# A change to a kernel

A Trainium2 kernel in Tile for eight cores. Each change is traced through the code before it is run; then its result is given, and at the end why.

## The inputs

From the reference program:

~~~python
D_MODEL = 1024
BATCH = 1
SEQ = 2048
DEPTH = 1
GRID_W = 64
HEAD_DIM = 64
ATTN_WIDTH = D_MODEL // 2
N_HEADS = ATTN_WIDTH // HEAD_DIM
N_KV_HEADS = max(1, N_HEADS // 4)
KV_WIDTH = N_KV_HEADS * HEAD_DIM
CONV_CH = D_MODEL - ATTN_WIDTH
CONV_GROUPS = 8
CONV_GROUP_DIM = CONV_CH // CONV_GROUPS
MIX_WIDTH = ATTN_WIDTH + CONV_CH
IN_COLS = ATTN_WIDTH + 2 * KV_WIDTH + 2 * CONV_CH
CONV_WIDTH = 31
FFN_CONV_WIDTH = 3
D_FF = (11 * D_MODEL // 4 + 127) // 128 * 128
ROPE_THETA = 10000.0
ROPE_FREQS = HEAD_DIM // 4
Q_BLOCK = 128
EPS = 1e-6
ALPHA = (2.0 * DEPTH) ** 0.25
BETA = (8.0 * DEPTH) ** -0.25
kernel_name = "hybrid_attn_conformer_convffn_deepnorm_adaln"
_first_inputs = setup_float32
_narrow_inputs = setup_float32
~~~

## The kernel

This version passes the check below. Lines that stand in the diff are not repeated here, as marked.

~~~python
# ... lines 1 to 3 stand in the diff
from concourse import libnrt, mybir
f32 = mybir.dt.float32
f32r = mybir.dt.float32r
bf = mybir.dt.bfloat16
AF = mybir.ActivationFunctionType
ALU = mybir.AluOpType
AX = mybir.AxisListType
PSUM = bass.MemoryType.PSUM
G8 = [list(range(8))]
EPS = 1e-6
ALPHA = 2.0 ** 0.25
def input_shard_spec():
    eight = ("core_a", "core_b", "hbm")
    return {"c": (None, eight), "w_ada": (None, eight, None)}
def _tables():
    s = 2048
    inv = (10000.0 ** (-np.arange(16, dtype=np.float32) / np.float32(16))).astype(np.float32)
    t = np.arange(s)
    ar = (t // 64).astype(np.float32)[:, None] * inv
    ac = (t % 64).astype(np.float32)[:, None] * inv
    ang = np.concatenate([ar, ar, ac, ac], 1)
    ang = np.concatenate([ang, ang], 1).T
    cs = np.stack([np.cos(ang), np.sin(ang)], 1).astype(np.float32)
    rt = np.zeros((128, 128), np.float32)
    for b in range(0, 128, 32):
        for d in range(16):
            rt[b + 16 + d, b + d] = -1.0
            rt[b + d, b + 16 + d] = 1.0
    bo = np.zeros((128, 128), np.float32)
    bo[:64, :64] = 1 / 64
    bo[64:, 64:] = 1 / 64
# ... lines 35 to 42 stand in the diff
    out = outs[0]
    PE, DVE, ACT, POOL, SP = nc.tensor, nc.vector, nc.scalar, nc.gpsimd, nc.sync
    pid = nc.partition_id()
    cs_np, const_np, mk_np = _tables()
    cs_d = nc.inline_tensor(cs_np)
    const_d = nc.inline_tensor(const_np)
# ... lines 49 to 65 stand in the diff
    e0 = E0.enter_context(tc.tile_pool(name="e0", bufs=1, side="right"))
    AT = ExitStack()
    at = AT.enter_context(tc.tile_pool(name="at", bufs=1))
    A_ = lambda shape, dt, name: at.tile(shape, dt, name=name)
# ... lines 70 to 144 stand in the diff
    DVE.tensor_scalar(se[:], se[:], 1.0, None, op0=ALU.add)
    sr = T([128, 1], f32, "sr")
    DVE.reciprocal(sr[:], se[:])
    sc = T([128, 1], f32, "sc")
    DVE.tensor_tensor(sc[:], cc_t[:], sr[:], op=ALU.mult)
    shl = T([128, 2], bf, "shl")
    DVE.tensor_copy(shl[:, 0:1], sc[:])
# ... lines 152 to 166 stand in the diff
        with tc.collective(replica_groups=G8, shared_outs=[allp[:]], sems=1) as cc:
# ... lines 168 to 277 stand in the diff
    with tc.collective(replica_groups=G8, shared_outs=[VA[:]], sems=1) as cc:
        cc.remote_dma_broadcast_einops(VA[:].rearrange("p r a b c -> p r (a b c)"),
                                       vown[:].rearrange("p a b c -> p (a b c)"),
                                       remote_sem=cc.sems[0], repeat="R p f -> S p R f")
# ... lines 282 to 369 stand in the diff
            cn = e3.tile([128, 256], bf, name="cn", tag="cn", bufs=2)
            DVE.tensor_tensor(cn[:], cen[:, g, :], rsb[:], op=ALU.mult)
            hn = e3.tile([128, 256], f32, name="hn", tag="hn", bufs=2)
# ... lines 373 to 466 stand in the diff
        cc.wait_inc(cc.sems[0], 16, acquire=[EG[:, 1:9, :]])
    DVE.tensor_copy(u2[:, :, 0], EG[:, bass.ds(pid, 1), 8:16].rearrange("p o f -> p (o f)"))
    DVE.tensor_copy(u2[:, :, 257], EG[:, bass.ds(pid + 2, 1), 0:8].rearrange("p o f -> p (o f)"))
    AT.close()
    E3.close()
    F = ExitStack()
    cpool = F.enter_context(tc.tile_pool(name="cp", bufs=1, side="right"))
    fs = F.enter_context(tc.tile_pool(name="fs", bufs=1))
    pf = F.enter_context(tc.tile_pool(name="ps2", bufs=1, space=PSUM))
# ... lines 476 to 481 stand in the diff
        for vg in range(2):
            SP.dma_start(out=wt[:, :, vg, :], in_=wup[:, :, vg * 2816 + ch * 256:vg * 2816 + ch * 256 + 256])
        for s in range(2):
            c = ch * 2 + s
            res = []
            for vg in (1, 0):
                pu = pf.tile([128, 512], f32, name="pu", tag="pu", bufs=4)
                for k in range(8):
                    PE.matmul(pu[:, 0:258], lhsT=wt[:, k, vg, s * 128:s * 128 + 128], rhs=u2[:, k, :], start=k == 0, stop=k == 7)
                ct = vg * 22 + c
                w = lambda i: fv[:, (i + 1) // 2, ((i + 1) % 2) * 44 + ct:((i + 1) % 2) * 44 + ct + 1]
                t = fs.tile([128, 256], f32, name="tc", tag="tc", bufs=4)
                ACT.activation(t[:], pu[:, 0:256], AF.Identity, bias=w(-1), scale=w(0))
                t2 = fs.tile([128, 256], f32, name="tc2", tag="tc2", bufs=4)
                DVE.scalar_tensor_tensor(t2[:], pu[:, 1:257], w(1), t[:], op0=ALU.mult, op1=ALU.add)
                t3 = fs.tile([128, 256], bf, name="tc3", tag="tc3", bufs=4)
                DVE.scalar_tensor_tensor(t3[:], pu[:, 2:258], w(2), t2[:], op0=ALU.mult, op1=ALU.add)
                res.append(t3)
# ... lines 500 to 526 stand in the diff
                r = arm.logical % 8
                base = arm.logical - r
                dst = libnrt.PhysicalAddress.from_phys(libnrt.logical_to_physical_core_id(base, arm.node_id_4),
                                                       node_id=arm.node_id_4)
                mask = libnrt.get_dma_mask_from_physical(arm.pa.phys, dst.phys)
                cc.remote_dma(C[:, r, :], zo[:], remote_sem=s, pid=dst.pnc, routing_id=dst.rid, dma_engine_mask=mask)
                if r == 0:
                    cc.wait_inc(s, 96, acquire=[C[:]])
        SP.dma_start(out=out[0].rearrange("(r t p) n -> t p r n", t=2, p=128)[qt], in_=C[:])
    CCS.close()
    F.close()
    E2.close()
    es.close()
~~~

## The check

Each version is built for the chip and then run in the instruction-level simulator with its race detector on. The run must end, and the outputs must be finite and agree with the reference within bounds. A version can fail by a data race, a semaphore race, a deadlock, NaN or inf, wrong values, a read of memory that it has not written, or a refusal by the build. The simulator fills memory that was never written with NaN and refuses most reads of bytes that still belong to an earlier tile. Tile gives a tile its slot at its first write; tiles of one tag take their slots in the order in which the code first writes them, while other ready work may be reordered; a deadlock over slots is found when the kernel is built.

## Change 1, to the kernel above

~~~diff
--- before.py
+++ after.py
@@ -1,3 +1,4 @@
+from contextlib import ExitStack
 import numpy as np
 import concourse.bass as bass
 import concourse.tile as tile
@@ -35,8 +36,8 @@
     mk = np.ones((8, 128, 2), np.float32)
     mk[0, :, 0] = 0
     mk[7, :, 1] = 0
-    consts = np.stack([np.eye(128, dtype=np.float32), rt, bo,
-                       np.full((128, 128), 1 / 512, np.float32), np.ones((128, 128), np.float32)], 1)
+    id32 = np.tile(np.eye(32, dtype=np.float32), (4, 1))
+    consts = np.concatenate([np.eye(128, dtype=np.float32), rt, bo, id32], 1)
     return np.ascontiguousarray(cs), np.ascontiguousarray(consts), mk
 def kernel(tc, ins, outs):
     nc = tc.nc
@@ -49,17 +50,17 @@
     mk_d = nc.inline_tensor(mk_np)
     x = ins["x"][0]
     w_in = ins["w_in"][0].rearrange("(k p) n -> p k n", p=128)
-    from contextlib import ExitStack
     es = ExitStack()
     pool = lambda name, **kw: es.enter_context(tc.tile_pool(name=name, **kw))
     P = pool("pers", bufs=1)
     WU = pool("wup", bufs=4)
     W = pool("work", bufs=2)
+    DR = es.enter_context(tc.tile_pool(name="dram", bufs=1, space=bass.MemoryType.DRAM))
     PS = ExitStack()
     ps = PS.enter_context(tc.tile_pool(name="ps1", bufs=1, space=PSUM))
     T = lambda shape, dt, name: P.tile(shape, dt, name=name)
-    def pa(name="pa", shape=(128, 512), dt=f32):
-        return ps.tile(list(shape), dt, name=name, tag="st", bufs=2)
+    def pb(name, shape=(128, 512), dt=f32):
+        return ps.tile(list(shape), dt, name=name, tag="b", bufs=3)
     E1 = ExitStack()
     e1 = E1.enter_context(tc.tile_pool(name="e1", bufs=1, side="right"))
     E0 = ExitStack()
@@ -70,75 +71,85 @@
     cc_t = T([128, 1], bf, "c_sb")
     SP.dma_start(out=cc_t[:], in_=ins["c"].rearrange("o p -> p o"))
     xo = T([128, 2, 1024], bf, "xo")
-    SP.dma_start(out=xo[:], in_=x[bass.ds(pid * 256, 256), :].rearrange("(t p) n -> p t n", p=128))
-    wada = e0.tile([128, 6144], bf, name="wada")
-    SP.dma_start(out=wada[:, 0:2048], in_=ins["w_ada"][0][:, 0:2048])
+    for t in range(2):
+        SP.dma_start(out=xo[:, t, :], in_=x[bass.ds(pid * 256 + t * 128, 128), :])
+    wada = e0.tile([128, 2048], bf, name="wada")
+    SP.dma_start(out=wada[:], in_=ins["w_ada"][0][:, 0:2048])
     xh = e0.tile([32, 1024], bf, name="xh")
-    ACT.dma_start(out=xh[0:16, :], in_=x[bass.ds(((pid + 7) % 8) * 256 + 240, 16), :])
-    ACT.dma_start(out=xh[16:32, :], in_=x[bass.ds(((pid + 1) % 8) * 256, 16), :])
-    cf = T([128, 5, 128], f32r, "cf")
-    POOL.dma_start(out=cf[:], in_=const_d[:, :, :])
-    ident, rotT, bones, ones512, ones = (cf[:, i, :] for i in range(5))
-    identb = T([128, 128], bf, "identb")
-    bonesb = T([128, 128], bf, "bonesb")
-    ones512b = T([128, 128], bf, "ones512b")
-    DVE.tensor_copy(identb[:], ident.bitcast(f32))
-    DVE.tensor_copy(ones512b[:], ones512.bitcast(f32))
-    DVE.tensor_copy(bonesb[:], bones.bitcast(f32))
-    wqk = e1.tile([128, 8, 640], f32r, name="wqk")
-    POOL.dma_start(out=wqk[:, :, 512:640], in_=w_in[:, :, 512:640])
-    for kv in range(2):
-        for j in range(4):
-            POOL.dma_start(out=wqk[:, :, j * 128 + kv * 64:j * 128 + kv * 64 + 64],
-                           in_=w_in[:, :, (kv * 4 + j) * 64:(kv * 4 + j) * 64 + 64])
+    SP.dma_start(out=xh[0:16, :], in_=x[bass.ds(((pid + 7) % 8) * 256 + 240, 16), :])
+    SP.dma_start(out=xh[16:32, :], in_=x[bass.ds(((pid + 1) % 8) * 256, 16), :])
+    cf = T([128, 416], f32r, "cf")
+    POOL.dma_start(out=cf[:], in_=const_d[:, :])
+    ident, rotT, bones, id32 = cf[:, 0:128], cf[:, 128:256], cf[:, 256:384], cf[:, 384:416]
+    wkv = e1.tile([128, 8, 256], bf, name="wkv")
+    SP.dma_start(out=wkv[:], in_=w_in[:, :, 512:768])
+    rows1 = e1.tile([128, 128], bf, name="rows1")
+    off = {"b_ada": 0, "q_norm_g": 48, "k_norm_g": 49}
+    SP.dma_start(out=rows1[0:48, :], in_=ins["b_ada"][0].rearrange("(r p) -> r p", p=128))
+    for n in ("q_norm_g", "k_norm_g"):
+        for kv in range(2):
+            SP.dma_start(out=rows1[off[n]:off[n] + 1, kv * 64:kv * 64 + 64], in_=ins[n][0:1, :])
     cs = A_([128, 2, 256], f32, "cs")
-    ACT.dma_start(out=cs[:], in_=cs_d[:, :, bass.ds(pid * 256, 256)])
+    SP.dma_start(out=cs[:], in_=cs_d[:, :, bass.ds(pid * 256, 256)])
     mk = T([128, 2], f32, "mk")
-    ACT.dma_start(out=mk[:], in_=mk_d[bass.ds(pid, 1), :, :].rearrange("o p f -> (o p) f"))
-    rows1 = e0.tile([128, 128], bf, name="rows1")
-    names = [("b_ada", 48), ("conv_dw_b", 4), ("conv_ln_g", 4), ("conv_ln_b", 4)]
-    off = {}
-    o = 0
-    for n, cnt in names:
+    SP.dma_start(out=mk[:], in_=mk_d[bass.ds(pid, 1), :, :].rearrange("o p f -> (o p) f"))
+    wqb = e1.tile([128, 8, 512], bf, name="wqb")
+    SP.dma_start(out=wqb[:], in_=w_in[:, :, 0:512])
+    o = 64
+    for n in ("conv_dw_b", "conv_ln_g", "conv_ln_b"):
         off[n] = o
-        ACT.dma_start(out=rows1[o:o + cnt, :], in_=ins[n][0].rearrange("(r p) -> r p", p=128))
-        o += cnt
+        SP.dma_start(out=rows1[o:o + 4, :].rearrange("r (c i) -> r c i", i=32),
+                     in_=ins[n][0].rearrange("(c r i) -> r c i", c=4, r=4))
+        o += 4
     off["attn_out_g"] = o
     for kv in range(2):
-        ACT.dma_start(out=rows1[o:o + 4, kv * 64:kv * 64 + 64], in_=ins["attn_out_g"][0, kv * 4:kv * 4 + 4, :])
+        SP.dma_start(out=rows1[o:o + 4, kv * 64:kv * 64 + 64], in_=ins["attn_out_g"][0, kv * 4:kv * 4 + 4, :])
     o += 4
     off["conv_out_g"] = o
-    ACT.dma_start(out=rows1[o:o + 4, :], in_=ins["conv_out_g"][0].rearrange("(r k) d -> r (k d)", k=2))
-    o += 4
-    for n in ("q_norm_g", "k_norm_g"):
-        off[n] = o
-        for kv in range(2):
-            ACT.dma_start(out=rows1[o:o + 1, kv * 64:kv * 64 + 64], in_=ins[n][0:1, :])
-        o += 1
-    nrow1 = o
-    rows2 = e0.tile([88, 2, 128], bf, name="rows2")
-    ACT.dma_start(out=rows2[0:44, 0, :], in_=ins["ffn_dw_b"][0].rearrange("(r p) -> r p", p=128))
-    for i, (a, b) in enumerate([(44, 0), (0, 1), (44, 1)]):
-        ACT.dma_start(out=rows2[a:a + 44, b, :], in_=ins["ffn_dw_w"][0, i, :].rearrange("(r p) -> r p", p=128))
-    cdw = e0.tile([31, 512], bf, name="cdw")
-    ACT.dma_start(out=cdw[:], in_=ins["conv_dw_w"][0])
-    SP.dma_start(out=wada[:, 2048:6144], in_=ins["w_ada"][0][:, 2048:6144])
-    wvg = e1.tile([128, 8, 1152], bf, name="wvg")
-    SP.dma_start(out=wvg[:, :, 0:128], in_=w_in[:, :, 640:768])
-    for i in range(2):
-        SP.dma_start(out=wvg[:, :, 128 + i * 512:640 + i * 512], in_=w_in[:, :, 768 + i * 512:1280 + i * 512])
-    gb = T([128, 4, 1024], bf, "gb")
-    for i, n in enumerate(("ln1_g", "ln1_b", "ln2_g", "ln2_b")):
-        SP.dma_start(out=gb[:, i, :], in_=ins[n][0].partition_broadcast(128))
+    SP.dma_start(out=rows1[o:o + 4, :], in_=ins["conv_out_g"][0].rearrange("(r k) d -> r (k d)", k=2))
+    nrow1 = o + 4
+    cdw = e1.tile([31, 512], bf, name="cdw")
+    SP.dma_start(out=cdw[:], in_=ins["conv_dw_w"][0])
+    wglu = e1.tile([128, 8, 1024], bf, name="wglu")
+    SP.dma_start(out=wglu[:, :, 0:512], in_=w_in[:, :, 768:1280])
+    SP.dma_start(out=wglu[:, :, 512:1024], in_=w_in[:, :, 1280:1792])
+    ACT.preload_act_table_set("natural_log_exp_and_others")
     epst = T([128, 1], f32, "epst")
     DVE.memset(epst[:], EPS)
     onet = T([128, 1], f32, "onet")
     DVE.memset(onet[:], 1.0)
     nhalf = T([128, 8], f32, "nhalf")
     POOL.memset(nhalf[:], -0.5)
+    ones512b = T([128, 128], bf, "ones512b")
+    DVE.memset(ones512b[:], 1 / 512)
+    vown = A_([128, 2, 2, 65], bf, "vown")
+    DVE.memset(vown[:, :, :, 64:65], 1.0)
+    mpad = A_([128, 2, 4, 65], f32r, "mpad")
+    DVE.memset(mpad[:].bitcast(f32), 0.0)
+    mB = A_([128, 2, 4], f32r, "mB")
+    KA = A_([128, 8, 256], f32r, "KA")
+    KB = A_([128, 8, 256], f32r, "KB")
+    POOL.memset(KA[64:128, :, :].bitcast(f32), 0.0)
+    POOL.memset(KA[64:65, :, :].bitcast(f32), -1.0)
+    POOL.memset(KB[0:64, :, :].bitcast(f32), 0.0)
+    POOL.memset(KB[0:1, :, :].bitcast(f32), -1.0)
     def rstd_small(dst, var, tmp, n=1, rows=128):
         DVE.tensor_scalar(tmp, var, EPS, None, op0=ALU.add)
         POOL.tensor_tensor(dst, tmp, nhalf[0:rows, 0:n], op=ALU.pow)
+    def stats_finish(st, rows=128):
+        mv = W.tile([128, 2], f32, name="mv")
+        DVE.bn_aggr(mv[0:rows, :], st[0:rows, :, :].rearrange("p a b -> p (a b)"))
+        ve = W.tile([128, 1], f32, name="ve")
+        rs = W.tile([128, 1], f32, name="rs")
+        rstd_small(rs[0:rows, :], mv[0:rows, 1:2], ve[0:rows, :], 1, rows)
+        nb = W.tile([128, 1], f32, name="nb")
+        DVE.scalar_tensor_tensor(nb[0:rows, :], mv[0:rows, 0:1], -1.0, rs[0:rows, :], op0=ALU.mult, op1=ALU.mult)
+        return mv, rs, nb
+    def ln_stats(src, rows=128):
+        st = W.tile([128, 2, 6], f32, name="st6")
+        for h in range(2):
+            DVE.bn_stats(st[0:rows, h, :], src[:, h * 512:h * 512 + 512])
+        return stats_finish(st, rows)
     se = T([128, 1], f32, "se")
     DVE.tensor_scalar(se[:], cc_t[:], -43.0, None, op0=ALU.max)
     ACT.activation(se[:], se[:], AF.Exp, scale=-1.0)
@@ -152,15 +163,12 @@
     DVE.tensor_tensor(shl[:, 1:2], sc[:], shl[:, 0:1], op=ALU.subtract)
     mod = T([128, 48], f32, "mod")
     vec = T([128, nrow1], f32, "vec")
-    pv = pa("pvec", (128, 128), bf)
-    PE.transpose(pv[:, 0:nrow1], rows1[0:nrow1, :], identb[0:nrow1, 0:nrow1])
-    DVE.tensor_copy(vec[:], pv[:, 0:nrow1])
-    for lo, hi in ((0, 16), (16, 48)):
+    identb = T([128, 128], bf, "identb")
+    def mod_stage(lo, hi, wsrc):
         n = hi - lo
-        pm = pa("pmod")
-        for m in range(lo, hi):
-            PE.matmul(pm[:, 2 * (m - lo):2 * (m - lo) + 2], lhsT=wada[:, m * 128:m * 128 + 128], rhs=shl[:],
-                      start=True, stop=True)
+        pm = pb("pmod")
+        for m in range(n):
+            PE.matmul(pm[:, 2 * m:2 * m + 2], lhsT=wsrc[:, m * 128:m * 128 + 128], rhs=shl[:], start=True, stop=True)
         part = T([128, n], f32, f"part{lo}")
         DVE.tensor_reduce(part[:], pm[:, 0:2 * n].rearrange("p (m t) -> p m t", t=2), axis=AX.X, op=ALU.add)
         allp = T([128, 8, n], f32, f"allp{lo}")
@@ -168,110 +176,83 @@
             cc.remote_dma_broadcast_einops(allp[:], part[:], remote_sem=cc.sems[0], repeat="R p f -> S p R f")
             cc.wait_inc(cc.sems[0], 16, acquire=[allp[:]])
         DVE.tensor_reduce(mod[:, lo:hi], allp[:].rearrange("p r m -> p m r"), axis=AX.X, op=ALU.add)
-        DVE.tensor_tensor(mod[:, lo:hi], mod[:, lo:hi], vec[:, off["b_ada"] + lo:off["b_ada"] + hi], op=ALU.add)
+        DVE.tensor_tensor(mod[:, lo:hi], mod[:, lo:hi], vec[:, lo:hi], op=ALU.add)
+    xn = e0.tile([128, 2, 1024], f32r, name="xn")
+    xhn = e0.tile([32, 1024], bf, name="xhn")
+    for t in range(2):
+        mv, rs, nb = ln_stats(xo[:, t, :])
+        ACT.activation(xn[:, t, :], xo[:, t, :], AF.Identity, bias=nb[:], scale=rs[:])
+    DVE.tensor_copy(identb[:], ident.bitcast(f32))
+    pv = pb("pvec", (128, 128), bf)
+    PE.transpose(pv[:, 0:50], rows1[0:50, :], identb[0:50, 0:50])
+    DVE.tensor_copy(vec[:, 0:50], pv[:, 0:50])
+    mod_stage(0, 16, wada)
+    mv, rs, nb = ln_stats(xh[:], 32)
+    DVE.tensor_scalar(xhn[:], xh[:], mv[0:32, 0:1], rs[0:32, :], op0=ALU.subtract, op1=ALU.mult)
     mod1 = T([128, 16], f32, "mod1")
     DVE.tensor_scalar(mod1[:, 0:8], mod[:, 8:16], 1.0, None, op0=ALU.add)
-    DVE.tensor_scalar(mod1[:, 8:16], mod[:, 32:40], 1.0, None, op0=ALU.add)
-    gate = T([128, 2, 1024], bf, "gate")
-    for gi in range(2):
-        for hf in range(2):
-            pg = pa("pgate")
-            for m in range(4):
-                dg = W.tile([128, 128], f32r, name="dg")
-                DVE.tensor_scalar(dg[:], ident.bitcast(f32),
-                                  mod[:, 16 + gi * 24 + hf * 4 + m:17 + gi * 24 + hf * 4 + m], None, op0=ALU.mult)
-                PE.matmul(pg[:, m * 128:m * 128 + 128], lhsT=ones, rhs=dg[:], start=True, stop=True)
-            ACT.copy(gate[:, gi, hf * 512:hf * 512 + 512], pg[:])
-    fv = T([128, 2, 88], f32, "fv")
-    for i in range(2):
-        pf = pa("pf", (128, 128), bf)
-        PE.transpose(pf[:, 0:88], rows2[:, i, :], identb[0:88, 0:88])
-        DVE.tensor_copy(fv[:, i, :], pf[:, 0:88])
-    cw = A_([128, 4, 31], bf, "cw")
-    for g in range(4):
-        pf = pa("pf", (128, 128), bf)
-        PE.transpose(pf[:, 0:31], cdw[:, g * 128:g * 128 + 128], identb[0:31, 0:31])
-        DVE.tensor_copy(cw[:, g, :], pf[:, 0:31])
-    def ln_stats(src, rows=128):
-        st = W.tile([128, 2, 6], f32, name="st6")
-        mv = W.tile([128, 2], f32, name="mv")
-        for h in range(2):
-            DVE.bn_stats(st[0:rows, h, :], src[:, h * 512:h * 512 + 512])
-        DVE.bn_aggr(mv[0:rows, :], st[0:rows, :, :].rearrange("p a b -> p (a b)"))
-        ve = W.tile([128, 1], f32, name="ve")
-        rs = W.tile([128, 1], f32, name="rs")
-        rstd_small(rs[0:rows, :], mv[0:rows, 1:2], ve[0:rows, :], 1, rows)
-        nb = W.tile([128, 1], f32, name="nb")
-        DVE.scalar_tensor_tensor(nb[0:rows, :], mv[0:rows, 0:1], -1.0, rs[0:rows, :], op0=ALU.mult, op1=ALU.mult)
-        return mv, rs, nb
-    xn = e0.tile([128, 3, 1024], f32r, name="xn")
-    POOL.memset(xn[:, 2, :].bitcast(f32), 0.0)
-    for t in range(3):
-        src, rows = (xo[:, t, :], 128) if t < 2 else (xh[:], 32)
-        mv, rs, nb = ln_stats(src, rows)
-        ACT.activation(xn[0:rows, t, :], src, AF.Identity, bias=nb[0:rows, :], scale=rs[0:rows, :])
+    wqk = e1.tile([128, 8, 640], f32r, name="wqk")
+    DVE.tensor_copy(wqk[:, :, 512:640], wkv[:, :, 0:128])
     u32 = e1.tile([128, 8, 256], f32r, name="u32")
     u16 = e1.tile([128, 8, 288], bf, name="u16")
     for d in range(8):
-        pt = pa("ptr")
+        pt = pb("ptr")
         dsl = slice(d * 128, d * 128 + 128)
         for t in range(2):
-            PE.transpose(pt[:, 16 + t * 128:144 + t * 128].bitcast(f32r), xn[:, t, dsl], ident)
-        PE.matmul(pt[:, 0:16], lhsT=xn[:, 2, dsl], rhs=ident[:, 0:16], start=True, stop=True)
-        PE.matmul(pt[:, 272:288], lhsT=xn[:, 2, dsl], rhs=ident[:, 16:32], start=True, stop=True)
-        ACT.activation(u32[:, d, :], pt[:, 16:272], AF.Identity, bias=mod[:, d:d + 1], scale=mod1[:, d:d + 1])
-        DVE.tensor_scalar(u16[:, d, :], pt[:, 0:288], mod1[:, d:d + 1], mod[:, d:d + 1], op0=ALU.mult, op1=ALU.add)
-    DVE.tensor_scalar(u16[:, :, 0:16], u16[:, :, 0:16], mk[:, 0:1], None, op0=ALU.mult)
-    DVE.tensor_scalar(u16[:, :, 272:288], u16[:, :, 272:288], mk[:, 1:2], None, op0=ALU.mult)
+            PE.transpose(pt[:, t * 128:128 + t * 128].bitcast(f32r), xn[:, t, dsl], ident)
+        if d % 3 < 2:
+            ACT.activation(u32[:, d, :], pt[:, 0:256], AF.Identity, bias=mod[:, d:d + 1], scale=mod1[:, d:d + 1])
+        else:
+            DVE.tensor_scalar(u32[:, d, :], pt[:, 0:256], mod1[:, d:d + 1], mod[:, d:d + 1], op0=ALU.mult, op1=ALU.add)
+    ph = pb("phalo", (128, 8, 32), bf)
+    for d in range(8):
+        PE.transpose(ph[:, d, :], xhn[:, d * 128:d * 128 + 128], identb[0:32, 0:32])
     E0.close()
     QW = ExitStack()
     qw = QW.enter_context(tc.tile_pool(name="qw", bufs=2, side="right"))
-    KA = A_([128, 8, 256], f32r, "KA")
-    KB = A_([128, 8, 256], f32r, "KB")
-    POOL.memset(KA[64:128, :, :].bitcast(f32), 0.0)
-    POOL.memset(KA[64:65, :, :].bitcast(f32), -1.0)
-    POOL.memset(KB[0:64, :, :].bitcast(f32), 0.0)
-    POOL.memset(KB[0:1, :, :].bitcast(f32), -1.0)
-    def qk(cols, nt, gname, dst):
+    wadb = qw.tile([128, 4096], bf, name="wadb", tag="wadb", bufs=1)
+    SP.dma_start(out=wadb[:], in_=ins["w_ada"][0][:, 2048:6144])
+    def qk(cols, nt, gname, dst, t1eng):
         n = nt * 256
-        pq = pa("pq")
+        pq = pb("pq")
         for j in range(nt):
             for k in range(8):
                 PE.matmul(pq[:, j * 256:j * 256 + 256], lhsT=wqk[:, k, cols + j * 128:cols + j * 128 + 128],
                           rhs=u32[:, k, :], start=k == 0, stop=k == 7)
-        sq = qw.tile([128, 512], f32r, name="sq")
-        qg = qw.tile([128, 512], f32r, name="qg")
+        sq = qw.tile([128, 512], f32r, name="sq", bufs=1)
+        qg = qw.tile([128, 512], f32r, name="qg", bufs=1)
         ACT.activation(sq[:, 0:n], pq[:, 0:n], AF.Square)
-        ACT.activation(qg[:, 0:n], pq[:, 0:n], AF.Copy, scale=vec[:, off[gname]:off[gname] + 1])
-        pms = pa("pms")
+        og = off[gname]
+        DVE.tensor_scalar(qg[:, 0:n], pq[:, 0:n], vec[:, og:og + 1], None, op0=ALU.mult)
+        pms = pb("pms")
         PE.matmul(pms[:, 0:n], lhsT=bones, rhs=sq[:, 0:n], start=True, stop=True)
-        lg = qw.tile([128, 512], f32, name="lg")
+        lg = qw.tile([128, 512], f32, name="lg", bufs=1)
         ACT.activation(lg[:, 0:n], pms[:, 0:n], AF.Ln, bias=epst[:])
         ACT.activation(lg[:, 0:n], lg[:, 0:n], AF.Exp, scale=-0.5)
-        pr = ps.tile([128, 512], f32, name="prot", tag="a", bufs=1)
+        pr = pb("prot")
         PE.matmul(pr[:, 0:n], lhsT=rotT, rhs=qg[:, 0:n], start=True, stop=True)
         v3 = lambda ap: ap[:, 0:n].rearrange("p (j t) -> p j t", t=256)
         cosb = cs[:, 0:1, :].to_broadcast([128, nt, 256])
         sinb = cs[:, 1:2, :].to_broadcast([128, nt, 256])
-        t1 = qw.tile([128, 512], f32, name="t1")
-        t2 = qw.tile([128, 512], f32, name="t2")
-        POOL.tensor_tensor(v3(t1), v3(qg[:].bitcast(f32)), cosb, op=ALU.mult)
+        t1 = qw.tile([128, 512], f32, name="t1", bufs=1)
+        t2 = qw.tile([128, 512], f32, name="t2", bufs=1)
+        t1eng.tensor_tensor(v3(t1), v3(qg[:].bitcast(f32)), cosb, op=ALU.mult)
         DVE.tensor_tensor(v3(t2), v3(pr), sinb, op=ALU.mult)
         DVE.tensor_tensor(t2[:, 0:n], t2[:, 0:n], t1[:, 0:n], op=ALU.add)
         DVE.tensor_tensor(dst, t2[:, 0:n], lg[:, 0:n], op=ALU.mult)
     kown = A_([128, 256], f32r, "kown")
-    qk(512, 1, "k_norm_g", kown[:])
+    qk(512, 1, "k_norm_g", kown[:], DVE)
     with tc.collective(replica_groups=G8, shared_outs=[KA[0:64, :, :], KB[64:128, :, :]], sems=1) as cc:
         cc.remote_dma_broadcast_einops(KA[0:64, :, :], kown[0:64, :], remote_sem=cc.sems[0], repeat="R p f -> S p R f")
         cc.remote_dma_broadcast_einops(KB[64:128, :, :], kown[64:128, :], remote_sem=cc.sems[0],
                                        repeat="R p f -> S p R f")
         cc.wait_inc(cc.sems[0], 32, acquire=[KA[0:64, :, :], KB[64:128, :, :]])
-    vown = A_([128, 2, 2, 65], bf, "vown")
-    DVE.memset(vown[:, :, :, 64:65], 1.0)
+    for d2 in range(4):
+        DVE.tensor_copy(u16[:, 2 * d2:2 * d2 + 2, 16:272], u32[:, 2 * d2:2 * d2 + 2, :].bitcast(f32))
     for t in range(2):
-        pvv = pa("pvv")
+        pvv = pb("pvv")
         for k in range(8):
-            PE.matmul(pvv[:, 0:128], lhsT=u16[:, k, 16 + t * 128:144 + t * 128], rhs=wvg[:, k, 0:128],
+            PE.matmul(pvv[:, 0:128], lhsT=u16[:, k, 16 + t * 128:144 + t * 128], rhs=wkv[:, k, 128:256],
                       start=k == 0, stop=k == 7)
         DVE.tensor_copy(vown[:, t, :, 0:64], pvv[:, 0:128].rearrange("p (v d) -> p v d", v=2))
     VA = A_([128, 8, 2, 2, 65], bf, "VA")
@@ -282,88 +263,141 @@
         cc.wait_inc(cc.sems[0], 16, acquire=[VA[:]])
     qa = A_([128, 4, 256], f32r, "qa")
     qb = A_([128, 4, 256], f32r, "qb")
+    for j in range(4):
+        for kv in range(2):
+            POOL.tensor_copy(wqk[:, :, j * 128 + kv * 64:j * 128 + kv * 64 + 64],
+                             wqb[:, :, (kv * 4 + j) * 64:(kv * 4 + j) * 64 + 64])
     for jj in range(2):
-        qk(jj * 256, 2, "q_norm_g", qa[:, jj * 2:jj * 2 + 2, :].rearrange("p j t -> p (j t)"))
+        qk(jj * 256, 2, "q_norm_g", qa[:, jj * 2:jj * 2 + 2, :].rearrange("p j t -> p (j t)"), POOL)
         ACT.copy(qb[:, jj * 2:jj * 2 + 2, :], qa[:, jj * 2:jj * 2 + 2, :].bitcast(f32))
+    ht = qw.tile([128, 8, 32], bf, name="ht", tag="ht", bufs=1)
+    b3 = lambda ap: ap.unsqueeze(2).to_broadcast([128, 8, 32])
+    DVE.tensor_tensor(ht[:], ph[:], b3(mod1[:, 0:8]), op=ALU.mult)
+    DVE.tensor_tensor(ht[:], ht[:], b3(mod[:, 0:8]), op=ALU.add)
+    DVE.tensor_scalar(u16[:, :, 0:16], ht[:, :, 0:16], mk[:, 0:1], None, op0=ALU.mult)
+    DVE.tensor_scalar(u16[:, :, 272:288], ht[:, :, 16:32], mk[:, 1:2], None, op0=ALU.mult)
     hT = A_([128, 4, 288], bf, "hT")
     for g in range(4):
-        pa_ = pa("pga")
-        pg_ = ps.tile([128, 512], f32, name="pgg", tag="a", bufs=1)
+        pa_ = pb("pga")
+        pg_ = ps.tile([128, 512], f32, name="pgg", tag="pv", bufs=1)
         for half, dst in ((1, pg_), (0, pa_)):
             for k in range(8):
-                c0 = 128 + half * 512 + g * 128
-                PE.matmul(dst[:, 0:288], lhsT=wvg[:, k, c0:c0 + 128], rhs=u16[:, k, :], start=k == 0, stop=k == 7)
+                c0 = half * 512 + g * 128
+                PE.matmul(dst[:, 0:288], lhsT=wglu[:, k, c0:c0 + 128], rhs=u16[:, k, :], start=k == 0, stop=k == 7)
         sg = qw.tile([128, 288], f32, name="sg")
         DVE.tensor_scalar(sg[:], pg_[:, 0:288], -43.0, None, op0=ALU.max)
         ACT.activation(sg[:], sg[:], AF.Exp, scale=-1.0)
         ACT.activation(sg[:], sg[:], AF.Ln, bias=onet[:])
         ACT.activation(sg[:], sg[:], AF.Exp, scale=-1.0)
         DVE.tensor_tensor(hT[:, g, :], pa_[:, 0:288], sg[:], op=ALU.mult)
+    pv = pb("pvec2", (128, 128), bf)
+    PE.transpose(pv[:, 0:nrow1 - 64], rows1[64:nrow1, :], identb[64:nrow1, 64:nrow1])
+    DVE.tensor_copy(vec[:, 64:nrow1], pv[:, 0:nrow1 - 64])
+    cw = A_([128, 4, 31], bf, "cw")
+    for g in range(4):
+        pf = pb("pfc", (128, 128), bf)
+        PE.transpose(pf[:, 0:31], cdw[:, g * 128:g * 128 + 128], identb[0:31, 0:31])
+        DVE.tensor_copy(cw[:, g, :], pf[:, 0:31])
+    id32b = T([128, 32], bf, "id32b")
+    DVE.tensor_copy(id32b[:], id32.bitcast(f32))
+    bonesb = T([128, 128], bf, "bonesb")
+    DVE.tensor_copy(bonesb[:], bones.bitcast(f32))
+    dgw = A_([128, 4, 31, 32], bf, "dgw")
+    for g in range(4):
+        POOL.tensor_tensor(dgw[:, g], id32b[:].unsqueeze(1).to_broadcast([128, 31, 32]),
+                           cw[:, g, :].unsqueeze(2).to_broadcast([128, 31, 32]), op=ALU.mult)
+    mod_stage(16, 48, wadb)
+    DVE.tensor_scalar(mod1[:, 8:16], mod[:, 32:40], 1.0, None, op0=ALU.add)
+    gcol = T([128, 2, 8], f32r, "gcol")
+    DVE.tensor_copy(gcol[:, 0, :], mod[:, 16:24])
+    DVE.tensor_copy(gcol[:, 1, :], mod[:, 40:48])
+    pgt = pb("pgt", (16, 128))
+    PE.transpose(pgt[:].bitcast(f32r), gcol[:].rearrange("p a b -> p (a b)"), ident)
+    grow = T([16, 128], bf, "grow")
+    ACT.copy(grow[:], pgt[:])
+    gdram = DR.tile([16, 128], bf, name="gdram")
+    SP.dma_start(out=gdram[:], in_=grow[:])
+    gate = T([128, 2, 1024], bf, "gate")
+    SP.dma_start(out=gate[:].rearrange("p a b -> p (a b)"),
+                 in_=gdram[:].rearrange("a b -> (a b)").partition_broadcast(128))
     QW.close()
     E1.close()
     E2 = ExitStack()
     e2 = E2.enter_context(tc.tile_pool(name="e2", bufs=1, side="right"))
     E3 = ExitStack()
     e3 = E3.enter_context(tc.tile_pool(name="e3", bufs=1, side="right"))
+    wpw = e3.tile([128, 4, 512], bf, name="wpw")
+    for c in range(4):
+        SP.dma_start(out=wpw[32 * c:32 * c + 32, :, :],
+                     in_=ins["w_conv_pw2"][0, 128 * c:128 * c + 128, :].rearrange("(r i) n -> i r n", i=32))
     wo = e2.tile([128, 8, 1024], bf, name="wo")
     wo_d = ins["w_o"][0]
     for kv in range(2):
         SP.dma_start(out=wo[kv * 64:kv * 64 + 64, 0:4, :],
                      in_=wo_d[kv * 256:kv * 256 + 256, :].rearrange("(j d) n -> d j n", d=64))
     SP.dma_start(out=wo[:, 4:8, :], in_=wo_d[512:1024, :].rearrange("(k p) n -> p k n", p=128))
-    wpw = e3.tile([128, 4, 512], bf, name="wpw")
-    SP.dma_start(out=wpw[:], in_=ins["w_conv_pw2"][0].rearrange("(k p) n -> p k n", p=128))
+    gb = e2.tile([128, 4, 1024], bf, name="gb")
+    for i, n in enumerate(("ln1_g", "ln1_b", "ln2_g", "ln2_b")):
+        SP.dma_start(out=gb[:, i, :], in_=ins[n][0].partition_broadcast(128))
+    rows2 = e3.tile([88, 2, 128], bf, name="rows2")
+    SP.dma_start(out=rows2[0:44, 0, :], in_=ins["ffn_dw_b"][0].rearrange("(r p) -> r p", p=128))
+    for i, (a, b) in enumerate([(44, 0), (0, 1), (44, 1)]):
+        SP.dma_start(out=rows2[a:a + 44, b, :], in_=ins["ffn_dw_w"][0, i, :].rearrange("(r p) -> r p", p=128))
     wd0 = e2.tile([128, 11, 1024], bf, name="wd0")
     wdd = ins["w_down"][0].rearrange("(k p) n -> p k n", p=128)
+    SP.dma_start(out=wd0[:], in_=wdd[:, 0:11, :])
+    for k in range(8):
+        POOL.tensor_tensor(wo[:, k, :], wo[:, k, :], gate[:, 0, :], op=ALU.mult)
     mixT = T([128, 8, 256], bf, "mixT")
-    mpad = A_([128, 2, 4, 65], f32r, "mpad")
-    DVE.memset(mpad[:].bitcast(f32), 0.0)
-    mB = A_([128, 2, 4], f32r, "mB")
-    def smax(qt):
+    def smax(qt, jp):
         qs = slice(qt * 128, qt * 128 + 128)
-        m4 = W.tile([128, 4, 2, 4], f32, name="m4")
-        for j in range(4):
+        m4 = W.tile([128, 2, 2, 4], f32, name="m4")
+        for ji in range(2):
+            j = jp * 2 + ji
             for ch in range(4):
                 mx = ps.tile([128, 2, 512], f32, name="mx", tag="mx", bufs=2)
                 PE.matmul(mx[:, 0, :], lhsT=qa[0:64, j, qs],
                           rhs=KA[0:64, ch * 2:ch * 2 + 2, :].rearrange("p r t -> p (r t)"), start=True, stop=True)
                 PE.matmul(mx[:, 1, :], lhsT=qb[64:128, j, qs],
                           rhs=KB[64:128, ch * 2:ch * 2 + 2, :].rearrange("p r t -> p (r t)"), start=True, stop=True)
-                DVE.tensor_reduce(m4[:, j, :, ch], mx[:], axis=AX.X, op=ALU.max)
-        DVE.tensor_reduce(mpad[:, qt, :, 64], m4[:, :, 0, :], axis=AX.X, op=ALU.max)
-        DVE.tensor_reduce(mB[:, qt, :], m4[:, :, 1, :], axis=AX.X, op=ALU.max)
-        pmx = ps.tile([128, 4, 128], f32, name="pmx", tag="a", bufs=1)
-        for j in range(4):
-            PE.matmul(pmx[0:65, j, :], lhsT=mpad[:, qt, j, :], rhs=ident, start=True, stop=True)
-        ACT.copy(qa[64:65, :, qs], pmx[64:65, :, :])
-        pmy = ps.tile([128, 4, 128], f32, name="pmy", tag="a", bufs=1)
-        for j in range(4):
-            PE.matmul(pmy[0:1, j, :], lhsT=mB[:, qt, j:j + 1], rhs=ident, start=True, stop=True)
-        ACT.copy(qb[0:1, :, qs], pmy[0:1, :, :])
-    def conv():
-        hc = e3.tile([128, 4, 256], bf, name="hc")
-        for g in range(4):
-            dgw = e3.tile([128, 31, 128], bf, name="dgw", tag="dgw", bufs=1)
-            POOL.tensor_tensor(dgw[:], identb[:].unsqueeze(1).to_broadcast([128, 31, 128]),
-                               cw[:, g, :].unsqueeze(2).to_broadcast([128, 31, 128]), op=ALU.mult)
-            pc = pa("pc")
-            for t in range(31):
-                PE.matmul(pc[:, 0:256], lhsT=dgw[:, t, :], rhs=hT[:, g, 1 + t:257 + t], start=t == 0, stop=t == 30)
-            ACT.activation(hc[:, g, :], pc[:, 0:256], AF.Identity, bias=vec[:, off["conv_dw_b"] + g:off["conv_dw_b"] + g + 1])
-        pmu = pa("pmu")
+                DVE.tensor_reduce(m4[:, ji, :, ch], mx[:], axis=AX.X, op=ALU.max)
+        js = slice(jp * 2, jp * 2 + 2)
+        DVE.tensor_reduce(mpad[:, qt, js, 64], m4[:, :, 0, :], axis=AX.X, op=ALU.max)
+        DVE.tensor_reduce(mB[:, qt, js], m4[:, :, 1, :], axis=AX.X, op=ALU.max)
+        pmx = pb("pmx", (128, 4, 128))
+        for ji in range(2):
+            PE.matmul(pmx[0:65, ji, :], lhsT=mpad[:, qt, jp * 2 + ji, :], rhs=ident, start=True, stop=True)
+        for ji in range(2):
+            PE.matmul(pmx[0:1, 2 + ji, :], lhsT=mB[:, qt, jp * 2 + ji:jp * 2 + ji + 1], rhs=ident, start=True, stop=True)
+        ACT.copy(qa[64:65, js, qs], pmx[64:65, 0:2, :])
+        DVE.tensor_copy(qb[0:1, js, qs], pmx[0:1, 2:4, :])
+    hc = e3.tile([128, 4, 256], bf, name="hc")
+    def conv_mm():
+        pc = [pb("pc0"), pb("pc1"), pb("pc2"), ps.tile([128, 512], f32, name="pc3", tag="pv", bufs=1)]
+        for t in range(31):
+            for c in range(4):
+                for r in range(4):
+                    PE.matmul(pc[r][32 * c:32 * c + 32, 0:256], lhsT=dgw[32 * r:32 * r + 32, c, t, :],
+                              rhs=hT[32 * r:32 * r + 32, c, 1 + t:257 + t], start=t == 0, stop=t == 30,
+                              tile_position=(32 * r, 32 * c))
+        for r in range(4):
+            ACT.activation(hc[:, r, :], pc[r][:, 0:256], AF.Identity,
+                           bias=vec[:, off["conv_dw_b"] + r:off["conv_dw_b"] + r + 1])
+    def conv_rest():
+        pmu = pb("pmu")
         for g in range(4):
             PE.matmul(pmu[:, 0:256], lhsT=ones512b[:], rhs=hc[:, g, :], start=g == 0, stop=g == 3)
         cen = e3.tile([128, 4, 256], bf, name="cen")
         csq = e3.tile([128, 4, 256], bf, name="csq")
         for g in range(4):
             DVE.tensor_tensor(cen[:, g, :], hc[:, g, :], pmu[:, 0:256], op=ALU.subtract)
-        ACT.activation(csq[:], cen[:], AF.Square)
-        pva = pa("pva")
+        POOL.tensor_tensor(csq[:], cen[:], cen[:], op=ALU.mult)
+        pva = pb("pva")
         for g in range(4):
             PE.matmul(pva[:, 0:256], lhsT=ones512b[:], rhs=csq[:, g, :], start=g == 0, stop=g == 3)
-        rs = e3.tile([128, 256], f32, name="rsc", tag="rsc", bufs=2)
+        rs = e3.tile([128, 256], f32, name="rsc", tag="rsc", bufs=1)
         ACT.activation(rs[:], pva[:, 0:256], AF.Ln, bias=epst[:])
-        rsb = e3.tile([128, 256], bf, name="rsb", tag="rsb", bufs=2)
+        rsb = e3.tile([128, 256], bf, name="rsb", tag="rsb", bufs=1)
         ACT.activation(rsb[:], rs[:], AF.Exp, scale=-0.5)
         hs = e3.tile([128, 4, 256], bf, name="hs")
         for g in range(4):
@@ -373,94 +407,130 @@
             og, ob = off["conv_ln_g"] + g, off["conv_ln_b"] + g
             DVE.tensor_scalar(hn[:], cn[:], vec[:, og:og + 1], vec[:, ob:ob + 1], op0=ALU.mult, op1=ALU.add)
             sg = e3.tile([128, 256], f32, name="sgc", tag="sgc", bufs=2)
-            DVE.tensor_scalar(sg[:], hn[:], -43.0, None, op0=ALU.max)
+            POOL.tensor_scalar(sg[:], hn[:], -43.0, None, op0=ALU.max)
             ACT.activation(sg[:], sg[:], AF.Exp, scale=-1.0)
             ACT.activation(sg[:], sg[:], AF.Ln, bias=onet[:])
             ACT.activation(sg[:], sg[:], AF.Exp, scale=-1.0)
-            DVE.tensor_tensor(hs[:, g, :], hn[:], sg[:], op=ALU.mult)
+            POOL.tensor_tensor(hs[:, g, :], hn[:], sg[:], op=ALU.mult)
         for g in range(4):
-            pw = pa("ppw")
+            pw = pb("ppw")
             for k in range(4):
                 PE.matmul(pw[:, 0:256], lhsT=wpw[:, k, g * 128:g * 128 + 128], rhs=hs[:, k, :], start=k == 0, stop=k == 3)
+            yw = e3.tile([128, 256], bf, name="yw", tag="yw", bufs=2)
+            ACT.copy(yw[:], pw[:, 0:256])
             sq = e3.tile([128, 256], bf, name="sqw", tag="sqw", bufs=2)
-            ACT.activation(sq[:], pw[:, 0:256], AF.Square)
-            pms = ps.tile([128, 512], f32, name="pmsw", tag="a", bufs=1)
+            POOL.tensor_tensor(sq[:], yw[:], yw[:], op=ALU.mult)
+            pms = pb("pmsw")
             PE.matmul(pms[:, 0:256], lhsT=bonesb[:], rhs=sq[:], start=True, stop=True)
             lg = e3.tile([128, 256], f32, name="lgw", tag="lgw", bufs=2)
             ACT.activation(lg[:], pms[:, 0:256], AF.Ln, bias=epst[:])
             ACT.activation(lg[:], lg[:], AF.Exp, scale=-0.5)
             og = off["conv_out_g"] + g
-            DVE.scalar_tensor_tensor(mixT[:, 4 + g, :], pw[:, 0:256], vec[:, og:og + 1], lg[:], op0=ALU.mult, op1=ALU.mult)
-    def attend(qt):
+            DVE.scalar_tensor_tensor(mixT[:, 4 + g, :], yw[:], vec[:, og:og + 1], lg[:], op0=ALU.mult, op1=ALU.mult)
+    ots = {}
+    def attend(qt, jp):
         qs = slice(qt * 128, qt * 128 + 128)
-        ot = W.tile([128, 4, 2, 64], bf, name="ot")
-        for kv in range(2):
-            KK, qq = (KA, qa) if kv == 0 else (KB, qb)
-            po = ps.tile([128, 4, 65], f32, name="po", tag="pv", bufs=1)
-            for kt in range(16):
-                pst = ps.tile([128, 512], f32, name="pst", tag="st", bufs=2)
-                PE.matmul(pst[:], lhsT=KK[:, kt // 2, (kt % 2) * 128:(kt % 2) * 128 + 128],
-                          rhs=qq[:, :, qs], start=True, stop=True)
-                pt = W.tile([128, 512], bf, name="pT", tag="pT", bufs=6)
-                ACT.activation(pt[:], pst[:], AF.Exp, scale=0.125)
-                for j in range(4):
-                    PE.matmul(po[:, j, :], lhsT=pt[:, j * 128:j * 128 + 128], rhs=VA[:, kt // 2, kt % 2, kv, :],
-                              start=(kt == 0 and j == 0), stop=(kt == 15 and j == 3), skip_group_check=True)
-            osb = W.tile([128, 4, 65], f32, name="osb")
-            DVE.tensor_copy(osb[:], po[:])
-            sq = W.tile([128, 4, 65], f32, name="osq")
-            POOL.tensor_tensor(sq[:], osb[:], osb[:], op=ALU.mult)
-            ss = W.tile([128, 4], f32, name="oss")
-            DVE.tensor_reduce(ss[:], sq[:, :, 0:64], axis=AX.X, op=ALU.add)
-            l2 = W.tile([128, 4], f32, name="ol2")
-            DVE.tensor_scalar(l2[:], sq[:, :, 64], EPS, None, op0=ALU.mult)
-            DVE.scalar_tensor_tensor(ss[:], ss[:], 1 / 64, l2[:], op0=ALU.mult, op1=ALU.add)
-            rr = W.tile([128, 4], f32, name="orr")
-            POOL.tensor_tensor(rr[:], ss[:], nhalf[:, 0:4], op=ALU.pow)
-            DVE.tensor_tensor(ot[:, :, kv, :], osb[:, :, 0:64], rr[:].unsqueeze(2).to_broadcast([128, 4, 64]), op=ALU.mult)
-        for j in range(4):
-            ptt = ps.tile([128, 128], bf, name="ptt", tag="a", bufs=1)
-            PE.transpose(ptt[:], ot[:, j, :, :].rearrange("p v d -> p (v d)"), identb[:])
+        js = slice(jp * 2, jp * 2 + 2)
+        po = ps.tile([128, 2, 2, 65], f32, name="po", tag="pv", bufs=1)
+        pts = {}
+        LAG = 2
+        for kt in range(16 + LAG):
+            if kt < 16:
+                pst = pb("pst")
+                for kv, (KK, qq) in enumerate(((KA, qa), (KB, qb))):
+                    PE.matmul(pst[:, kv * 256:kv * 256 + 256], lhsT=KK[:, kt // 2, (kt % 2) * 128:(kt % 2) * 128 + 128],
+                              rhs=qq[:, js, qs], start=True, stop=True)
+                pt = W.tile([128, 2, 2, 128], bf, name="pT", tag="pT", bufs=6)
+                ACT.activation(pt[:].rearrange("p a b c -> p (a b c)"), pst[:], AF.Exp, scale=0.125)
+                pts[kt] = pt
+            if kt >= LAG:
+                k2 = kt - LAG
+                pt = pts.pop(k2)
+                for kv in range(2):
+                    for ji in range(2):
+                        PE.matmul(po[:, kv, ji, :], lhsT=pt[:, kv, ji, :], rhs=VA[:, k2 // 2, k2 % 2, kv, :],
+                                  start=(k2 == 0 and kv == 0 and ji == 0), stop=(k2 == 15 and kv == 1 and ji == 1),
+                                  skip_group_check=True)
+        osb = W.tile([128, 2, 2, 65], f32, name="osb")
+        DVE.tensor_copy(osb[:], po[:])
+        sq = W.tile([128, 2, 2, 65], f32, name="osq")
+        POOL.tensor_tensor(sq[:], osb[:], osb[:], op=ALU.mult)
+        ss = W.tile([128, 2, 2], f32, name="oss")
+        DVE.tensor_reduce(ss[:], sq[:, :, :, 0:64], axis=AX.X, op=ALU.add)
+        l2 = W.tile([128, 2, 2], f32, name="ol2")
+        DVE.tensor_scalar(l2[:], sq[:, :, :, 64], EPS, None, op0=ALU.mult)
+        DVE.scalar_tensor_tensor(ss[:], ss[:], 1 / 64, l2[:], op0=ALU.mult, op1=ALU.add)
+        rr = W.tile([128, 2, 2], f32, name="orr")
+        POOL.tensor_tensor(rr[:].rearrange("p a b -> p (a b)"), ss[:].rearrange("p a b -> p (a b)"), nhalf[:, 0:4], op=ALU.pow)
+        ot = W.tile([128, 2, 2, 64], bf, name="ot")
+        DVE.tensor_tensor(ot[:].rearrange("p j v d -> p v j d"), osb[:, :, :, 0:64],
+                          rr[:].unsqueeze(3).to_broadcast([128, 2, 2, 64]), op=ALU.mult)
+        for ji in range(2):
+            j = jp * 2 + ji
+            ptt = pb("ptt", (128, 128), bf)
+            PE.transpose(ptt[:], ot[:, ji, :, :].rearrange("p v d -> p (v d)"), identb[:])
             og = off["attn_out_g"] + j
             DVE.tensor_scalar(mixT[:, j, qs], ptt[:], vec[:, og:og + 1], None, op0=ALU.mult)
     x1 = T([128, 2, 1024], bf, "x1")
     u2 = T([128, 8, 258], bf, "u2")
+    def res_ln(psum, resid, gi, dst):
+        y = W.tile([128, 1024], f32, name="y", bufs=1)
+        st = W.tile([128, 2, 6], f32, name="st6")
+        for h in range(2):
+            hs_ = slice(h * 512, h * 512 + 512)
+            DVE.scalar_tensor_tensor(y[:, hs_], resid[:, hs_], ALPHA, psum[:, h, :], op0=ALU.mult, op1=ALU.add)
+            DVE.bn_stats(st[:, h, :], y[:, hs_])
+        mv, rs, nb = stats_finish(st)
+        xb = W.tile([128, 1024], bf, name="xb", bufs=1)
+        ACT.activation(xb[:, 0:512], y[:, 0:512], AF.Identity, bias=nb[:], scale=rs[:])
+        DVE.tensor_scalar(xb[:, 512:1024], y[:, 512:1024], mv[:, 0:1], rs[:], op0=ALU.subtract, op1=ALU.mult)
+        for h in (1, 0):
+            hs_ = slice(h * 512, h * 512 + 512)
+            DVE.tensor_tensor(xb[:, hs_], xb[:, hs_], gb[:, gi, hs_], op=ALU.mult)
+            DVE.tensor_tensor(dst[:, hs_], xb[:, hs_], gb[:, gi + 1, hs_], op=ALU.add)
     def post(qt):
         qs = slice(qt * 128, qt * 128 + 128)
         pw = ps.tile([128, 2, 512], f32, name="pwo", tag="mx", bufs=2)
         for n in range(2):
-            for k in range(8):
-                PE.matmul(pw[:, n, :], lhsT=mixT[:, k, qs], rhs=wo[:, k, n * 512:n * 512 + 512], start=k == 0, stop=k == 7)
-        y = W.tile([128, 1024], f32, name="y", bufs=1)
-        DVE.tensor_tensor(y[:], pw[:].rearrange("p a b -> p (a b)"), gate[:, 0, :], op=ALU.mult)
-        DVE.scalar_tensor_tensor(y[:], xo[:, qt, :], ALPHA, y[:], op0=ALU.mult, op1=ALU.add)
-        mv, rs, nb = ln_stats(y[:])
-        xb = W.tile([128, 1024], bf, name="xb", bufs=1)
-        ACT.activation(xb[:], y[:], AF.Identity, bias=nb[:], scale=rs[:])
-        DVE.tensor_tensor(xb[:], xb[:], gb[:, 0, :], op=ALU.mult)
-        DVE.tensor_tensor(x1[:, qt, :], xb[:], gb[:, 1, :], op=ALU.add)
+            for k in (4, 5, 6, 7, 0, 1, 2, 3):
+                PE.matmul(pw[:, n, :], lhsT=mixT[:, k, qs], rhs=wo[:, k, n * 512:n * 512 + 512], start=k == 4, stop=k == 3)
+        res_ln(pw, xo[:, qt, :], 0, x1[:, qt, :])
         mv, rs, nb = ln_stats(x1[:, qt, :])
         x2 = W.tile([128, 1024], bf, name="x2", bufs=1)
-        ACT.activation(x2[:], x1[:, qt, :], AF.Identity, bias=nb[:], scale=rs[:])
+        ACT.activation(x2[:, 0:512], x1[:, qt, 0:512], AF.Identity, bias=nb[:], scale=rs[:])
+        DVE.tensor_scalar(x2[:, 512:1024], x1[:, qt, 512:1024], mv[:, 0:1], rs[:], op0=ALU.subtract, op1=ALU.mult)
         for d in range(8):
-            ptt = ps.tile([128, 128], bf, name="ptt", tag="a", bufs=1)
+            ptt = pb("ptt", (128, 128), bf)
             PE.transpose(ptt[:], x2[:, d * 128:d * 128 + 128], identb[:])
-            DVE.tensor_scalar(u2[:, d, 1 + qt * 128:129 + qt * 128], ptt[:], mod1[:, 8 + d:9 + d], mod[:, 24 + d:25 + d],
-                              op0=ALU.mult, op1=ALU.add)
-    smax(0)
-    conv()
-    smax(1)
-    attend(0)
+            dst = u2[:, d, 1 + qt * 128:129 + qt * 128]
+            if d % 2:
+                DVE.tensor_scalar(dst, ptt[:], mod1[:, 8 + d:9 + d], mod[:, 24 + d:25 + d], op0=ALU.mult, op1=ALU.add)
+            else:
+                ACT.activation(dst, ptt[:], AF.Identity, bias=mod[:, 24 + d:25 + d], scale=mod1[:, 8 + d:9 + d])
+    EG = T([128, 10, 16], bf, "EG")
+    POOL.memset(EG[:], 0.0)
+    smax(0, 0)
+    conv_mm()
+    smax(0, 1)
+    attend(0, 0)
+    conv_rest()
+    smax(1, 0)
+    attend(0, 1)
+    smax(1, 1)
     post(0)
-    attend(1)
+    attend(1, 0)
+    attend(1, 1)
+    ACT.preload_act_table_set("gelu_and_others")
+    fv = T([128, 2, 88], f32, "fv")
+    for i in range(2):
+        pf = pb("pf", (128, 128), bf)
+        PE.transpose(pf[:, 0:88], rows2[:, i, :], identb[0:88, 0:88])
+        DVE.tensor_copy(fv[:, i, :], pf[:, 0:88])
     post(1)
     PS.close()
-    SP.dma_start(out=wd0[:], in_=wdd[:, 0:11, :])
     ed = T([128, 2, 8], bf, "ed")
     DVE.tensor_copy(ed[:, 0, :], u2[:, :, 1])
     DVE.tensor_copy(ed[:, 1, :], u2[:, :, 256])
-    EG = T([128, 10, 16], bf, "EG")
-    POOL.memset(EG[:], 0.0)
     with tc.collective(replica_groups=G8, shared_outs=[EG[:, 1:9, :]], sems=1) as cc:
         cc.remote_dma_broadcast_einops(EG[:, 1:9, :], ed[:].rearrange("p a b -> p (a b)"), remote_sem=cc.sems[0],
                                        repeat="R p f -> S p R f")
@@ -476,6 +546,12 @@
     wup = ins["w_up"][0].rearrange("(k p) n -> p k n", p=128)
     wd1 = fs.tile([128, 11, 1024], bf, name="wd1")
     SP.dma_start(out=wd1[:], in_=wdd[:, 11:22, :])
+    Cs = [cpool.tile([128, 8, 1024], bf, name=f"C{qt}") for qt in range(2)]
+    wds = lambda k: (wd0, wd1)[k // 11][:, k % 11, :]
+    for k in range(22):
+        POOL.tensor_tensor(wds(k), wds(k), gate[:, 1, :], op=ALU.mult)
+        if k in (11, 15):
+            POOL.memset(Cs[(k - 11) // 4][:], 0.0)
     act = fs.tile([128, 22, 256], bf, name="act")
     for ch in range(11):
         wt = WU.tile([128, 8, 2, 256], bf, name="wu", tag="wu", bufs=4)
@@ -500,27 +576,17 @@
             ge = fs.tile([128, 256], bf, name="ge", tag="ge", bufs=2)
             ACT.activation(ge[:], res[0][:], AF.Gelu)
             DVE.tensor_tensor(act[:, c, :], ge[:], res[1][:], op=ALU.mult)
-    Cs = [cpool.tile([128, 8, 1024], bf, name=f"C{qt}") for qt in range(2)]
-    for C in Cs:
-        POOL.memset(C[:], 0.0)
     CCS = ExitStack()
     cc = CCS.enter_context(tc.collective(replica_groups=G8, shared_outs=[C[:] for C in Cs], sems=2))
     outq = []
     for qt in range(2):
         pd = pf.tile([128, 2, 512], f32, name="pd", tag="pd", bufs=2)
-        for k in range(22):
-            for n in range(2):
-                PE.matmul(pd[:, n, :], lhsT=act[:, k, qt * 128:qt * 128 + 128], rhs=(wd0, wd1)[k // 11][:, k % 11, n * 512:n * 512 + 512],
+        for n in range(2):
+            for k in range(22):
+                PE.matmul(pd[:, n, :], lhsT=act[:, k, qt * 128:qt * 128 + 128], rhs=wds(k)[:, n * 512:n * 512 + 512],
                           start=k == 0, stop=k == 21)
-        y = W.tile([128, 1024], f32, name="y", bufs=1)
-        DVE.tensor_tensor(y[:], pd[:].rearrange("p a b -> p (a b)"), gate[:, 1, :], op=ALU.mult)
-        DVE.scalar_tensor_tensor(y[:], x1[:, qt, :], ALPHA, y[:], op0=ALU.mult, op1=ALU.add)
-        mv, rs, nb = ln_stats(y[:])
-        xb = W.tile([128, 1024], bf, name="xb", bufs=1)
-        ACT.activation(xb[:], y[:], AF.Identity, bias=nb[:], scale=rs[:])
-        DVE.tensor_tensor(xb[:], xb[:], gb[:, 2, :], op=ALU.mult)
         zo = fs.tile([128, 1024], bf, name="zo", tag="zo", bufs=2)
-        DVE.tensor_tensor(zo[:], xb[:], gb[:, 3, :], op=ALU.add)
+        res_ln(pd, x1[:, qt, :], 2, zo[:])
         C, s = Cs[qt], cc.sems[qt]
         if True:
             for arm in tc.SwitchCoreId([mybir.EngineType.Pool], n=512):
~~~

### Trace

**1. Hunks, in order.**
- Import moved. Constants become `[128,416]`, with `id32` replacing the 1/512 and ones blocks.
- Pool `DR` in DRAM is added. PSUM tag `b` (3 slots) replaces `st` and `a`.
- Loads: `wada` is split, and `wkv`, `wqb`, `wglu`, `rows1`, `cdw` sit in `e1`. Memsets move up.
- `vec` is filled in two pieces. `mod_stage` runs twice. The halo goes through `xhn` and `ph`.
- `qk` takes an engine. `u16` is filled from `u32` and `ht`. `dgw` is compact, and the gate goes through `gdram`.
- `gb` and `wd0` load early in `e2`. `wo` is scaled by the gate.
- `smax` and `attend` work per pair `jp`. `conv_mm` uses `tile_position`. `res_ln` is new.
- `wds(k)` is scaled on POOL, and the `C` memsets sit inside that loop.

**2. PSUM banks.** `b` takes 3 banks, `mx` 2 x 2 = 4, and `pv` 1, so the sum is 8. `pmx` is 4 x 128 x 4 = 2048 B, one bank. `po` is 2 x 2 x 65 x 4 = 1040 B. The later pool holds `pu` 4 and `pd` 4. Eight exactly.

**3. SBUF at the fullest points, each tile rounded to 32 B.**
- Pers: xo, gate, mixT, x1 at 4096 each, u2 4128, cf 1664, allp 1536, fv 704, vec 352, EG 320, and small tiles, for 27008.
- `WU` is 32768. `W`: pT 6144, osb and osq 4224, y, xb, x2 8192, ot 1024, small 704, for 20288.
- `at`: KA and KB 16384, qa and qb 8192, dgw 7936, VA 4160, hT 2304, mpad 2080, cs 2048, kown 1024, vown 544, cw 256, mB 32, for 44960.
- `e1`: 4096 + 256 + 8192 + 1024 + 16384 + 20480 + 8192 + 4608 = 63232.
- `qw`: wadb 8192, five single 2048 tiles 10240, sg 2304, ht 512, for 21248.
- Total 209504 against about 208 KiB, which leaves about 3,300.
- FFN phase: 80064 (pers, WU, W) + e2 47104 + cp 32768 + fs 49152 = 209088, also inside.

The Trainium skill's SBUF page gives about 208 KiB usable, so both fit narrowly.

**4. `rows1` and `vec`.** Rows 0–47 hold b_ada, 48 and 49 the q and k gains, and 50–63 nothing. Rows 64–67, 68–71, 72–75, 76–79, 80–83 hold the rest, so `nrow1` = 84. Are rows 50–63 read? The transposes take `rows1[0:50, :]` and `rows1[64:nrow1, :]` with `identb[64:nrow1, 64:nrow1]`, the same base partition and a true identity block. `vec[:, 50:64]` is unwritten and no index reaches it.

**5. Early normalisation.** `identb` is copied from `ident` before `pvec`. `mod_stage(0, 16, wada)` uses columns 0–2047. `mod_stage(16, 48, wadb)` indexes m = 0..31, the last slice ending at 4096, matching `w_ada[:, 2048:6144]`. Each `pm` group is a single matmul, so a later start clears bits but no data.

**6. Can `ph` starve tag `b`?** `ph` holds one slot until `ht`, past three `qk` calls. In `qk`, `pq` and `pms` take the other two. `pr` needs `pq` back, which `sq` and `qg` release without `pr`. `ht` waits only on `ph`, `mod` and `mod1`. No cycle.

**7. `u16` coverage.** Columns 16:272 come from `u32`, and 0:16 and 272:288 from `ht`. That is all 288. The V matmul starts at column 16. The GLU matmul comes after the `ht` writes. `ht` has one PSUM input (`ph`) and one SBUF operand, which VectorE allows.

**8. Weights.** `wkv` covers columns 512–767, with K in 0:128 and V in 128:256. `wqk[:, :, 512:640]` is written by DVE before the K call, and columns 0:512 by POOL before the Q calls with the old head permutation. `c0 = half * 512 + g * 128` matches `wglu` starting at 768.

**9. `conv_mm`, the riskiest access.** Row tiles of one tiling mode writing one bank and quadrant together would collide. Row tile r writes only `pc[r]`, a separate bank each (three `b` slots and `pv`). The four column tiles inside a bank sit at partitions 32c, different quadrants; the skill's PSUM page lets column tiles share a bank, and `start` clears only the written quadrants.
- t = 0 starts each (r, c); t = 15 accumulates; t = 30 stops, reading columns 31:287 of 288.
- Output partition 32c + i of `pc[r]` is channel 128c + 32r + i. The `conv_dw_b` rows use `"(c r i) -> r c i"`, and `wpw` uses `"(r i) n -> i r n"` at partitions 32c. They agree.
- Slots: `pmx` of `smax(0, 0)` is freed by its two copies, and `pc0`–`pc2` then fill `b`, freed by the ACT reads before `smax(0, 1)` needs one. `pgg` frees `pv` earlier, and `po` follows `pc3`.

**10. `smax`.** Rows 64 of slots 0–1 and row 0 of slots 2–3 share `pmx`. ACT reads partition 64 and DVE partition 0, different quadrants, and Tile orders same-bank pairs in any case. Each `attend(qt, jp)` follows its own `smax`.

**11. `attend`.** kt = 0 and 1 only produce; kt = 2 consumes 0; kt = 17 consumes 15. Three `pT` tiles live at once, against six slots. The only `start` is k2 = 0, kv = 0, ji = 0; the other three column groups find cleared bits and overwrite. `ot` is viewed `p v j d` against `osb` in kv, ji order, so heads match.

**12. Gate.** `pgt` row a*8+b holds `gcol[p,a,b]`, so flat `gdram` is a*1024 + b*128 + p, matching `gate`. Is the DRAM read ordered after the write? Both touch the tile `gdram`, and Tile generates that wait. Scaling columns of `wo` and of `w_down` equals scaling the product. `res_ln` then drops the multiply, so the gate is applied once.

**13. Lifetimes.** `rows2` and `wpw` are in `e3` and read before `E3.close()`. `gb`, `wo` and `wd0` are in `e2`, closed last. `cdw` and `rows1` are read before `E1.close()`. `C` is memset at k = 11 and 15, indices 0 and 1, before its collective. `EG` is cleared before its exchange.

**14. Engine rules.** New POOL operands (`cen`, `hn`, `sg`, `yw`, `wo`, `wds(k)` among them) are all SBUF. Each `res_ln` DVE operation has one PSUM input. After the gelu set is preloaded, `post(1)` needs only Identity on ACT; its rstd uses POOL `pow`.

**15. Weighing.** No fault found. The riskiest access is the tiled convolution, closed by `pc[r][32 * c:32 * c + 32, 0:256]`, one bank per row tile. What remains is the narrow SBUF margin and builder rules not printed. The forecast is a pass.

Verdict before the run: it passes the check (chance of passing: 79 in 100).

### Result

The version passed the check.

## Why change 1 passed

A near version deadlocked:

~~~text
concourse.bass_interp.DeadlockException: Deadlock detected!
Tile wu_2621 (needed by I-2622, InstDMACopy from kernel.py::559) is waiting for a slot of tag 'wu' (without tag= or offset=, a tile's tag is its name) of pool 'wup' (bufs=4); all of that tag's slots are held by wu_2345, wu_2414, wu_2483, wu_2552.
If the tiles on a line above must be live at the same time, raise bufs= for their tag or give some of them another tag.
Core 0, ins I-314, BassTilePoolBoundary (release boundary of pool e0) from kernel.py::210 deadlocked waiting for instruction I-564, InstMatmult from kernel.py::294 to complete in instruction I-314
[cut]
~~~

From that version to this one (the hunks that bear on the fault; one other is left out):

~~~diff
--- before.py
+++ after.py
@@ -84,5 +84,5 @@
     wkv = e1.tile([128, 8, 256], bf, name="wkv")
     SP.dma_start(out=wkv[:], in_=w_in[:, :, 512:768])
-    rows1 = e0.tile([128, 128], bf, name="rows1")
+    rows1 = e1.tile([128, 128], bf, name="rows1")
     off = {"b_ada": 0, "q_norm_g": 48, "k_norm_g": 49}
     SP.dma_start(out=rows1[0:48, :], in_=ins["b_ada"][0].rearrange("(r p) -> r p", p=128))
@@ -109,5 +109,5 @@
     SP.dma_start(out=rows1[o:o + 4, :], in_=ins["conv_out_g"][0].rearrange("(r k) d -> r (k d)", k=2))
     nrow1 = o + 4
-    cdw = e0.tile([31, 512], bf, name="cdw")
+    cdw = e1.tile([31, 512], bf, name="cdw")
     SP.dma_start(out=cdw[:], in_=ins["conv_dw_w"][0])
     wglu = e1.tile([128, 8, 1024], bf, name="wglu")
~~~

The riskiest move is the late reading of `rows1` and `cdw`. Both are now transposed after `E0.close()`, at `PE.transpose(pv[:, 0:nrow1 - 64], rows1[64:nrow1, :], ...)` and at `pfc`. What keeps this right is `rows1 = e1.tile(...)` and `cdw = e1.tile(...)`, because `E1.close()` stands after both reads.

The near version took both tiles from `e0`. Its message says that the release boundary of `e0` waits for matmul I-564. Counting the printed lines puts that instruction at the `pvec2` transpose of `rows1`.

`qw` is opened after `E0.close()` on the same side and likely takes the released bytes. The transpose stands behind the `qk` and GLU matmuls, because tiles of tag `b` are first written in code order. Those need `sq`, `qg` and `sg` from `qw`, so each side waits for the other. The wait for a `wu` slot is likely a consequence: its four holders are released only by the later FFN matmuls.

The rule comes from the message and the code: a pool's release waits for the last access to its tiles, so no such access may depend on memory that the release frees. In the kernel before the change both tiles lay in `e0`, but every read of them stood before `E0.close()`.

Tile found the cycle while building, so nothing reached a chip.

The trace in hindsight. Right, decided by step 13: "`cdw` and `rows1` are read before `E1.close()`". It did not ask what `E0.close()` waits for.

Step 6 is false: "`ht` waits only on `ph`, `mod` and `mod1`". `ht` is a tile of `qw`, so it also waits for its own space, likely freed by `e0`.

Step 14 is false: "Each `res_ln` DVE operation has one PSUM input". Only the `scalar_tensor_tensor` reads PSUM; the others read SBUF.

Step 13 is inexact where it says that `e2` is "closed last": `es.close()` follows `E2.close()`. Every read of `gb`, `wo` and `wd0` stands before both.

The byte sums of step 3 recount to 209504 and 209088. The pass settles the narrow fit and the slot order for the build, and in the simulator the row-tile writes; on a chip, not run.

To carry over. When a change moves a tile's last read past the close of its pool, check that the tile comes from a pool closed after that read, and whether work ahead of the read needs the memory that the close frees.
